# Transformer layer with attention, retention, gated mixing and convolutional feed-forward

A Trainium2 kernel in Tile, and a series of changes to it. Each change is traced through the code, then its result is given.

The kernel runs one layer over 1024 prompt columns and 32 sample columns, with activations kept transposed in `X` as high and low parts and most products formed by the three matmuls of `mm3`. Large projections use a seven-product block scheme: `in_pair` handles two 128-column weight blocks over two halves of the columns, keeps its sums in three PSUM banks, and queues a post-processing step in `PEND` that `flush` runs during the next half or after the pair. `sample` and `head` compute retention for the sample and prompt columns, `head` carrying a state from block to block, and `z_sums` and `load_z` prepare operands for the next projection. Loads go mostly through `nc.sync` and stores through `nc.gpsimd`, with intermediates in DRAM tiles. Tile orders reads and writes of every tile and gives out slots by tag; tag `T` serves the large [128, 1056] tiles.

## The inputs

The reference program's inputs, by name, type and shape:

~~~text
x_prompt: float32 [1, 1024, 1024]
x_sample: float32 [8, 4, 1024]
cache_k: float32 [1, 8, 128, 2, 64]
cache_v: float32 [1, 8, 128, 2, 64]
state_ret: float32 [1, 8, 4, 128, 256]
state_conv: float32 [1, 8, 2, 6144]
w_in: float32 [1, 1024, 5888]
attn_sinks: float32 [1, 8]
w_a_proj: float32 [1, 512, 1024]
w_r_proj: float32 [1, 1024, 1024]
w_o: float32 [1, 1024, 1024]
g_pre_mix: float32 [1, 1024]
g_post_mix: float32 [1, 1024]
g_pre_ffn: float32 [1, 1024]
g_post_ffn: float32 [1, 1024]
w_up: float32 [1, 1024, 6144]
conv_w: float32 [1, 3, 6144]
conv_b: float32 [1, 6144]
w_down: float32 [1, 3072, 1024]
~~~

## The kernel

This version passes the check below. Parts that the changes do not touch are left out, as marked.

~~~python
import itertools
import numpy as np
from contextlib import ExitStack
import concourse.bass as bass
import concourse.tile as tile
from concourse import mybir
from concourse.masks import make_identity
F32 = mybir.dt.float32
F32R = mybir.dt.float32r
U32 = mybir.dt.uint32
AF = mybir.ActivationFunctionType
ALU = mybir.AluOpType
AX = mybir.AxisListType
PSUM = bass.MemoryType.PSUM
DRAM = bass.MemoryType.DRAM
P = 128
D = 1024
KD = D // P
SEQ = 1024
NB = 8
DB, DS = 8, 4
NS = DB * DS
T = NS + SEQ
SMP = 8
CHUNKS = [(0, 288), (288, 384), (672, 384)]
CTILES = [(8, 0, 1), (2, 3, 4), (5, 6, 7)]
LCHUNKS = [(0, 416), (416, 384), (800, 256)]
LTILES = [(8, 0, 1, 2), (3, 4, 5), (6, 7)]
PAST = 4096
DFF = 3072
F2 = 2 * DFF
NPAIR = DFF // P
SLICE = 4
EPS = 1e-6
NEG = -1e30
Q0, K0, V0, QR0, KR0, VR0, GR0, GA0, GM0 = (
    0, 512, 640, 768, 1280, 1792, 2816, 3840, 4864)
GAMMA = [1.0 - 2.0 ** (-5 - h) for h in range(4)]
DK_SCALE = 128.0 ** -0.5
def rows(tt):
    return NS if tt == SMP else P
def cols(tt):
    return slice(0, NS) if tt == SMP else slice(NS + P * tt, NS + P * tt + P)
def constants():
    f = np.float32
    pos = np.concatenate([np.tile(PAST + np.arange(DS), DB), np.arange(SEQ)]).astype(f)
# ... lines 47 to 54 left out
    th = (pos[None, :] * ang[:, None]).astype(f)
    rcos, rsin = np.cos(th).astype(f), np.sin(th).astype(f)
    rsin[0::2] *= f(-1)
    i = np.arange(P)
    up = np.zeros((P, 2, P), np.uint32)
# ... lines 60 to 62 left out
    smask = np.full((P, T), NEG, f)
    dmask = np.zeros((P, 4, 2, P), f)
    oeps = np.ones((P, 2, 4), f)
    kdec = np.zeros((P, 2, 4), f)
# ... lines 67 to 74 left out
    for h in range(4):
        g = np.float64(GAMMA[h])
        dmask[:, h, 0, :] = np.where(i[:, None] <= i[None, :],
                                     (g ** -(i + 1.0) * DK_SCALE)[:, None], 0)
        oeps[:, 0, h] = EPS * g ** (-2.0 * (i + 1.0))
# ... lines 80 to 83 left out
        for r in range(P):
            j = r % NS
            dmask[r, h, 1, j:(j // DS + 1) * DS] = g ** -(j % DS + 1.0) * DK_SCALE
    return dict(acos=acos, asin=asin, rcos=rcos, rsin=rsin, up=up, tri=tri, smask=smask,
                dmask=dmask, oeps=oeps, kdec=kdec, bm=bm)
A_SHUF = [i + 8 if i < 8 else (i - 8 if i < 16 else i) for i in range(32)]
R_SHUF = [i ^ 1 for i in range(32)]
NPRE = 3
N_T = 16
A11, A12, A22, S1, S2, S3, S4 = range(7)
PORD = (A11, A12, S2, S3, A22, S1, S4)
HW = T // 4
ROWS_A22 = [(0, NS), (NS, P), (NS + P, HW - NS - P), (2 * HW + 8, P), (2 * HW + 8 + P, P)]
ROWS_S4 = [(HW, P), (HW + P, P), (2 * HW - 8, 16)]
LASTP = [(0, 136, [(3 * HW, 8), (3 * HW + 8, P)]), (136, 128, [(3 * HW + 136, P)])]
NU = 6 * DB
UW = NU + 2 + SEQ
def trunk(ctx, tc, I, O):
    nc = tc.nc
    mult, add, sub = ALU.mult, ALU.add, ALU.subtract
    V, S, G, TE = nc.vector, nc.scalar, nc.gpsimd, nc.tensor
    ld, st = nc.sync, nc.gpsimd
    def pool(name, bufs=1, stack=None, side="right", **kw):
        if stack is not None:
            kw.update(side=side, reuse_waits="tile")
        return (stack or ctx).enter_context(tc.tile_pool(name=name, bufs=bufs, **kw))
    w_in, w_up, w_down = I["w_in"][0], I["w_up"][0], I["w_down"][0]
    w_o, w_a, w_r = I["w_o"][0], I["w_a_proj"][0], I["w_r_proj"][0]
    xp, xs_in = I["x_prompt"][0], I["x_sample"].rearrange("b t d -> (b t) d")
    dram = pool("dram", space=DRAM)
    gm_d = dram.tile([2 * KD, P, T], F32, name="gm_d")
    a_d = dram.tile([KD, P, T], F32, name="a_d")
    z_d = dram.tile([4, P, 7, 2, HW], F32, name="z_d")
    r_d = dram.tile([4, 1, P, KD, 2 * P], F32, name="r_d")
    new_d = dram.tile([2, NS, P], F32, name="new_d")
    qk_d = dram.tile([4, 2, P, T], F32, name="qk_d")
    gr_d = dram.tile([4, 2, P, T], F32, name="gr_d")
    v_d = dram.tile([4, NB + 1, P, 256], F32, name="v_d")
    x2_d = dram.tile([NB + 1, P, D], F32, name="x2_d")
    h_d = dram.tile([NPAIR, P, T], F32, name="h_d")
    t_d = dram.tile([NPAIR // 2, P, 4, 2, HW], F32, name="t_d")
    s_d = dram.tile([4, 3, P, KD, 2 * P], F32, name="s_d")
# ... lines 126 to 132 left out
    def ppool(name, bufs, stack):
        return pool(name, bufs, stack=stack, side="left", space=PSUM)
    def small_pools():
        return [ppool(n, b, ps_stack) for n, b in (("pmm", 2), ("pa", 3), ("pb", 2), ("pc1", 1))]
    pmm, pa, pb, pc1 = small_pools()
    def TT(name, shape=(P, T), dt=F32):
        return tpool.tile(list(shape), dt, name=name, tag="T")
    rt_stack, ph_stack, sm_stack = (ExitStack() for _ in range(3))
    rpool = pool("rpool", 3, stack=rt_stack)
    def RT(name):
        return rpool.tile([P, 384], F32, name=name, tag="rope")
    def pin(ins):
        tc.keep_in_program_order(ins)
    PIN = [False]
    def pinned(ins):
        if PIN[0]:
            pin(ins)
    def psum(pl, tag, dt=F32):
        return pl.tile([P, 512], dt, name="ps_" + tag, tag=tag)
    def ps_mm():
        return psum(pmm, "mm")
    def ps_a(dt=F32):
        return psum(pa, "a", dt)
    def ps_b(dt=F32):
        return psum(pb, "b", dt)
    def ps_c(dt=F32):
        return psum(pc1, "c", dt)
    def ps_8(j=0):
        return psum(p8, "mt"[j])
    def ps_t():
        return ps_8(1)
    ident = cst.tile([P, P], F32, name="ident")
    make_identity(nc, ident)
    mhalf = cst.tile([P, 16], F32, name="mhalf")
    G.memset(mhalf, -0.5)
    X = (xpool.tile([P, KD, T], F32R, name="xh"), xpool.tile([P, KD, T], F32R, name="xl"))
    def f32(ap):
        return ap.bitcast(F32)
    def ew(eng, out, in0, in1, op):
        if eng is V:
            pinned(V.scalar_tensor_tensor(out=out, in0=in0, scalar=1.0, in1=in1, op0=mult, op1=op))
        else:
            eng.tensor_tensor(out=out, in0=in0, in1=in1, op=op)
    def split(hi, lo, src, eng=None):
        pinned(S.copy(out=hi, in_=src))
        ew(eng or V, lo, src, f32(hi), sub)
    def weights(k, n, parts, where=None, eng=None, later=None):
        raw = wraw.tile([P, k, n], F32, name="w_raw", tag="raw")
        for dst, src in parts:
            ld.dma_start(out=dst(raw), in_=src)
        if where is not None:
            tag = {"tag": "T"} if where is tpool else {"bufs": 2}
            hi = where.tile([P, k, n], F32R, name="w_hiT", **tag)
            lo = where.tile([P, k, n], F32R, name="w_loT", **tag)
        else:
            hi = wsp.tile([P, k, n], F32R, name="w_hi", tag="hi")
            lo = wsp.tile([P, k, n], F32R, name="w_lo", tag="lo")
        if later is not None:
            later.append(lambda: pinned(S.copy(out=hi, in_=raw)))
            later.append(lambda: ew(eng or V, lo, raw, f32(hi), sub))
            return hi, lo
# ... lines 194 to 196 left out
    def wcols(w, c0, n, r0=0, k=KD, **kw):
        src = w[r0:r0 + k * P, c0:c0 + n].rearrange("(k p) n -> p k n", p=P)
        return weights(k, n, [(lambda r: r, src)], **kw)
    def mm3(ps, wh, wl, xh, xl, start, stop, **kw):
        TE.matmul(ps, wh, xh, start=start, stop=False, **kw)
        TE.matmul(ps, wh, xl, start=False, stop=False, **kw)
        TE.matmul(ps, wl, xh, start=False, stop=stop, **kw)
    def sample_cols(t):
        for i in range(2):
            G.tensor_copy(out=t[:, :, NS * i:NS * i + NS], in_=X[i][:, :, 0:NS])
    def actX(k, c0, n):
        return X[0][:, k, c0:c0 + n], X[1][:, k, c0:c0 + n]
    def gemm_chunk(w, act, c0, n, nk=KD, n0=0, ps=None):
        wh, wl = w
        ps = ps_mm() if ps is None else ps
        for k in range(nk):
            xh, xl = act(k, c0, n)
            mm3(ps[:, :n], wh[:, k, n0:n0 + P], wl[:, k, n0:n0 + P], xh, xl, k == 0, k == nk - 1)
        return ps[:, :n]
    def gemm(w, act, evac, nk=KD, n0=0):
        for ci, (c0, n) in enumerate(CHUNKS):
            evac(ci, c0, n, gemm_chunk(w, act, c0, n, nk, n0))
    def rsqrt_mean(ss, n, r, c, eps=EPS):
        ms = sml.tile([P, 16], F32, name="ms")
        pinned(V.tensor_scalar(out=ms[:r, :c], in0=ss, scalar1=1.0 / n, scalar2=eps, op0=mult, op1=add))
        rs = sml.tile([P, 16], F32, name="rs")
        G.tensor_tensor(out=rs[:r, :c], in0=ms[:r, :c], in1=mhalf[:r, :c], op=ALU.pow)
        return rs[:r, :c]
    def quad_sums(w, d, m, pt, kk, q, eng=None):
        eng = eng or V
        q = q[:, :, :2 * P]
        for u in range(2):
            r0, c0 = 1024 * pt + 512 * kk, (m + 4 * u) * P
            pin(ld.dma_start(out=q[:, :, u * P:u * P + P],
                             in_=w[r0:r0 + 512, c0:c0 + P].rearrange("(k p) n -> p k n", p=P)))
        a11, a12, a21, a22 = (q[:, r::2, u * P:u * P + P] for u in range(2) for r in range(2))
        ew(eng, a22, a21, a22, add)
        ew(V, a21, a11, a21, sub)
        ew(eng, a11, a22, a11, sub)
        ew(eng, a12, a12, a11, sub)
        st.dma_start(out=d[m, pt, :, 4 * kk:4 * kk + 4], in_=q)
    def down_sums(n, q, eng=None):
        quad_sums(w_down, s_d, n // 6, n // 2 % 3, n % 2, q, eng)
    def quad_weights(raw, w, d, p, c, pt):
# ... lines 241 to 249 left out
        hi = wsp.tile([P, KD, P], F32R, name="w_hi", tag="hi")
        lo = wsp.tile([P, KD, P], F32R, name="w_lo", tag="lo")
        split(hi, lo, raw)
        return hi, lo
    NSPL = [0]
    wx = {}
    def w_split(src, eng):
        NSPL[0] += 1
        if NSPL[0] % 7 == 0:
            t = wx["sum"].tile([P, 8, P], F32R, name="w7x")
        else:
            t = wsp.tile([P, 8, P], F32R, name="w7", tag=("hi", "lo")[NSPL[0] % 7 % 2])
        S.copy(out=t[:, 0:4], in_=src)
        ew(eng, t[:, 4:8], src, f32(t)[:, 0:4], sub)
        return t
    NRAW = [0]
    def pair_weights(w, c0, c1):
        r = []
        for c in (c0, c1):
            NRAW[0] += 1
            raw = (wx["raw"] if NRAW[0] % 3 == 0 else wraw).tile([P, KD, P], F32, name="w_raw", tag="raw")
            ld.dma_start(out=raw, in_=w[:, c:c + P].rearrange("(k p) n -> p k n", p=P))
            r.append(raw)
        return r[0][:, 0:4], r[0][:, 4:8], r[1][:, 0:4], r[1][:, 4:8]
    def pair_split(ws):
        a11, a12, a21, a22 = ws
        s1, s2 = [wx["sum"].tile([P, 4, P], F32, name="s%d" % q) for q in range(2)]
        yield w_split(a11, V)
        ew(V, s1, a21, a22, add)
        yield w_split(s1, V)
        ew(V, s2, s1, a11, sub)
        yield w_split(s2, V)
        yield w_split(a12, V)
        ew(V, a21, a11, a21, sub)
        yield w_split(a21, V)
        yield w_split(a22, V)
        ew(V, a12, a12, s2, sub)
        yield w_split(a12, V)
    def quad(j, r, half, a, b):
        c = (2 * j + half) * HW
        return [f32(x)[:, 4 * r:4 * r + 4, c + a:c + b] for x in X]
    def combos(j, a, b, tiles):
# ... lines 292 to 299 left out
        ew(V, t, t, b21[1], add)
    def t1(j, out, t2, eng):
        b22 = quad(j, 1, 1, 0, HW)
        ew(eng, out, b22[0], t2, sub)
        ew(eng, out, out, b22[1], add)
    def b12_X(j):
        c = (2 * j + 1) * HW
        return X[0][:, 0:4, c:c + HW], X[1][:, 0:4, c:c + HW]
    def xop(ex, p, j, k):
        if (p, j) in ex:
            return ex[p, j][0][:, k], ex[p, j][1][:, k]
        r, half = {A11: (0, 0), A12: (1, 0), S1: (0, 1), S4: (1, 1)}[p]
        c = (2 * j + half) * HW
        return X[0][:, 4 * r + k, c:c + HW], X[1][:, 4 * r + k, c:c + HW]
# ... lines 314 to 366 left out
    def load_x(dst, tt):
        return ld.dma_start(out=dst, in_=xs_in if tt == SMP else xp[tt * P:(tt + 1) * P, :])
# ... lines 369 to 378 left out
    def bcast(vec, name):
        t = TT(name, (P, D))
        ld.dma_start(out=t, in_=vec.partition_broadcast(P))
        return t
# ... lines 383 to 390 left out
    def norm_load(tt):
        xt = (TT("xt", (P, D)) if tt in (SMP, 0, 1) else p0.tile([P, D], F32, name="xt", bufs=2))[:rows(tt)]
        pin(load_x(xt, tt))
        return xt
    def norm_square(xt):
        n = xt.shape[0]
        xn = p0.tile([P, D], F32, name="xn", bufs=3)[:n]
        ss = sml.tile([P, 1], F32, name="ss")[:n]
        pinned(S.activation(xn, xt, AF.Square, accum_out=ss))
        return xn, ss
    def norm_scale(xn, xt, r, g, n=slice(0, D)):
        pinned(V.scalar_tensor_tensor(out=xn[:, n], in0=xt[:, n], scalar=r, in1=g, op0=mult, op1=mult))
    def norm_in(tt, xt=None):
        n = rows(tt)
        xt = norm_load(tt) if xt is None else xt
        xn, ss = norm_square(xt)
        norm_scale(xn, xt, rsqrt_mean(ss, D, n, 1), g_pre[:n])
        PIN[0] = False
        to_X(xn, tt, ps_a)
    attp = pool("attp", 1, stack=at_stack)
    p0 = pool("p0", 1, stack=ph_stack)
    g_row = p0.tile([1, D], F32, name="g_row")
    one = p0.tile([1, P], F32, name="one")
# ... lines 414 to 417 left out
    g_pre = p0.tile([P, D], F32, name="g_pre")
# ... lines 419 to 422 left out
    kv8 = attp.tile([P, 2, 2, P], F32, name="kv8")
    kT8 = attp.tile([P, NS], F32, name="kT8")
    qs8 = attp.tile([P, 2, 4, NS], F32, name="qs8")
# ... lines 426 to 460 left out
    def q_weights(j, **kw):
        def src(c0):
            return w_in[:, c0:c0 + 64].rearrange("(k p) n -> p k n", p=P)
        return weights(KD, P, [(lambda r: r[:, :, 0:64], src(64 * j)),
                               (lambda r: r[:, :, 64:128], src(256 + 64 * j))], **kw)
# ... lines 466 to 491 left out
    def gain(hf):
        pin(S.copy(out=g_pre[:, hs[hf]], in_=gps[hf]))
# ... lines 494 to 525 left out
    def AT(name, shape, dt=F32, **kw):
        return ap.tile(list(shape), dt, name=name, **kw)
# ... lines 528 to 552 left out
    def attn_pair(jp, blk):
# ... lines 554 to 568 left out
        negm = sml.tile([P, 4], F32, name="negm")
        V.tensor_reduce(out=negm, in_=comb, axis=AX.X, op=ALU.max, negate=True)
        den = sml.tile([P, 4], F32, name="den")
# ... lines 572 to 588 left out
        for v in range(2):
            ops = [(vS[v][:, blk - 1, :], ph), (dS[v][:, blk - 1, :], pc)] if blk else [(vS[v][:, 0, :], ph)]
            for i, (w, pr) in enumerate(ops):
                for s in range(2):
                    TE.matmul(po[:, v], w, pr[:, s, 2 * v:2 * v + 2, :],
                              start=i == 0 and s == 0, stop=i == len(ops) - 1 and s == 1)
            a, b = halves[v], halves[1 - v]
            S.copy(out=tmp[a], in_=po[b, v])
            V.tensor_tensor(out=tmp[a], in0=po[a, v], in1=tmp[a], op=add)
        for jj in range(2):
            split(qS[2 * jp + jj][0][:, c], qS[2 * jp + jj][1][:, c], tmp[:, jj])
    for j in range(2, 4):
        qS.append([TT("qS%d%d" % (j, v), dt=F32R) for v in range(2)])
    for blk in range(NB):
        attn_pair(0, blk)
# ... lines 604 to 606 left out
    for blk in range(NB):
        attn_pair(1, blk)
    smask, cvt, ckT = TT("smask"), TT("cvt", (P, DB, P)), TT("ckT", (P, DB * P))
    ld.dma_start(out=smask, in_=I["smask"])
    ld.dma_start(out=cvt, in_=I["cache_v"][0].rearrange("b r k d -> r b (k d)"))
# ... lines 612 to 615 left out
    for v in range(2):
        sc = TT("sc", (P, T + 1))
        lq = qs8[:, v].rearrange("p g t -> p (g t)")
        for c0, n, rhs in ((0, 512, ckT[:, 0:512]), (512, 512, ckT[:, 512:]), (SEQ, NS, kT8)):
# ... lines 620 to 623 left out
        negm = sml.tile([P, 1], F32, name="negm8")
        V.tensor_reduce(out=negm, in_=sc, axis=AX.X, op=ALU.max, negate=True)
        den = sml.tile([P, 4], F32, name="den")[:, :1]
        S.activation(sc, sc, AF.Exp, bias=negm, accum_out=den)
        V.reciprocal(out=den, in_=den)
        V.tensor_scalar(out=sc, in0=sc, scalar1=den, scalar2=None, op0=mult)
        pT = AT("pT", (P, DB, P), tag="pc", bufs=2)
        for q in range(2):
# ... lines 632 to 644 left out
    for j in range(4):
        split(qS[j][0][:, 0:NS], qS[j][1][:, 0:NS], o8[:, NS * j:NS * j + NS])
    for h in range(1, 4):
        project_v(h, x8v)
# ... lines 649 to 654 left out
    pb = ppool("pb", 2, ps_stack)
    wx["sum"], wx["raw"] = pool("wsum", 1, stack=sm_stack), wraw
    p2 = pool("p2", 1, stack=ph_stack)
    def quarters(t):
        return t.rearrange("p (k x) -> p k x", k=4)
    def actA(k, c0, n):
        return qS[k][0][:, c0:c0 + n], qS[k][1][:, c0:c0 + n]
    def attn_proj(mm):
        def src(r0):
            return w_a[r0:r0 + 256, 256 * mm:256 * mm + 256].rearrange("(g d) n -> d g n", d=64)
        w = weights(4, 256, [(lambda r: r[0:64], src(0)), (lambda r: r[64:128], src(256))])
        for half in range(2):
            y = p2.tile([P, T], F32, name="y_a", bufs=2)
            for c0, n in CHUNKS[1:] + CHUNKS[:1]:
                S.copy(out=y[:, c0:c0 + n], in_=gemm_chunk(w, actA, c0, n, 4, half * P, ps_a()))
            st.dma_start(out=gm_d[2 * mm + half], in_=y)
    ex1 = {}
    def x_sums(j):
        b12 = b12_X(j)
        t2, t3, t, u1 = tiles = [p2.tile([P, 4, HW], F32, name="ts%d" % q) for q in range(4)]
        combos(j, 0, HW, tiles[:3])
        t1(j, u1, t2, V)
        split(*b12, u1)
        for p, src in ((S2, t2), (S3, t3), (A22, t)):
            ex1[p, j] = [TT("ex", (P, 4, HW), F32R) for _ in range(2)]
            split(*ex1[p, j], src)
    for mm in range(4):
        attn_proj(mm)
# ... lines 683 to 686 left out
    def ST(name, shape, dt=F32, **kw):
        return rp.tile(list(shape), dt, name=name, **kw)
    def of_half(d, j):
        return d.rearrange("i p t -> p i t")[:, :, 2 * HW * j:2 * HW * (j + 1)]
    def both(t):
        return t.rearrange("p (i c) -> p i c", i=2)
    def post_qk(h):
        def post(j, o):
            c, d = (t[:, 2 * HW * j:2 * HW * (j + 1)] for t in (rcos, rsin))
            for i in range(2):
                sh, x = ST("sh", (P, 2 * HW)), both(o)[:, i]
                V.stream_shuffle(sh, x, R_SHUF)
                ew(G, x, x, c, mult)
                ew(V, sh, sh, d, mult)
                ew(G, x, x, sh, add)
            st.dma_start(out=of_half(qk_d[h], j), in_=both(o))
        return post
    def post_gate(h):
        def post(j, o):
            S.activation(o, o, AF.Silu)
            st.dma_start(out=of_half(gr_d[h], j), in_=both(o))
        return post
    def post_ga(m):
        def post(j, o):
            y = ST("zt", (P, T), bufs=2)
            ld.dma_start(out=both(y), in_=of_half(gm_d[m:m + 2], j))
            S.activation(o, o, AF.Sigmoid)
            ew(V, o, o, y, mult)
            st.dma_start(out=of_half(a_d[m:m + 2], j), in_=both(o))
        return post
    def post_gm(m):
        def post(j, o):
            st.dma_start(out=of_half(gm_d[KD + m:KD + m + 2], j), in_=both(o))
        return post
    pairs = [(QR0 + P * h, KR0 + P * h, post_qk(h)) for h in range(4)]
    pairs += [(GR0 + 256 * h, GR0 + 256 * h + P, post_gate(h)) for h in range(4)]
    pairs += [(GA0 + m * P, GA0 + m * P + P, post_ga(m)) for m in range(0, KD, 2)]
    pairs += [(GM0 + m * P, GM0 + m * P + P, post_gm(m)) for m in range(0, KD, 2)]
    def in_ahead(n):
        ws = pair_split(pair_weights(w_in, *pairs[n][:2]))
        return itertools.chain([next(ws) for _ in range(NPRE)], ws)
    PW, PEND = [in_ahead(0)], []
    def in_pair(n):
        ws, post, ops = PW[0], pairs[n][2], {}
        for j in range(2):
            o = TT("pair")
            c11, c12, c21, c22 = (o[:, HW * i:HW * i + HW] for i in range(4))
            bk = [psum(pq, "q%d" % b)[:, :HW] for b in range(3)]
            for p in (A11, S1, S2, A12, S3, A22, S4):
                t = ops[p] = next(ws) if j == 0 else ops[p]
                ps = bk[{A11: 0, A12: 0, S2: 1, S3: 1, A22: 1, S1: 2, S4: 2}[p]]
                if p == S2:
                    if n == j == 0:
                        TE.matmul(ps, t[:, 0], xop(ex1, p, j, 0)[0], start=True, stop=True)
                    S.copy(out=ps, in_=bk[0])
                for k in range(4):
                    xh, xl = xop(ex1, p, j, k)
                    mm3(ps, t[:, k], t[:, 4 + k], xh, xl, p in (A11, S1) and k == 0, k == 3,
                        skip_group_check=p not in (A11, S1))
                if p == S2:
                    flush()
                if p in (A12, S1, S2, A22):
                    S.copy(out={A12: c11, S1: c22, S2: c12, A22: c21}[p], in_=ps)
                elif p != A11:
                    c = c22 if p == S3 else c12
                    V.tensor_tensor(out=c, in0=ps, in1=c, op=add)
            if j == 1 and n + 1 < len(pairs):
                PW[0] = in_ahead(n + 1)
            PEND.append((post, j, o))
    def flush():
        while PEND:
            post, j, o = PEND.pop(0)
            post(j, o)
    rcos, rsin = ST("rcos", (P, T)), ST("rsin", (P, T))
    ld.dma_start(out=rcos, in_=I["rcos"])
    ld.dma_start(out=rsin, in_=I["rsin"])
    oeps = wx["sum"].tile([P, 2, 4], F32, name="oeps")
    kdec = wx["sum"].tile([P, 2, 4], F32, name="kdec")
# ... lines 765 to 769 left out
    QD = 2 * NS + DS
    q8d = [q8[:, NS * i:NS * i + QD * DB].rearrange("p (b x) -> p b x", x=QD)[:, :, 0:DS]
           for i in range(2)]
    z8 = wx["sum"].tile([P, 4, 2, NS], F32, name="z8")
    def rep(a):
        return a.rearrange("p (o t) -> p o t", o=1).broadcast_to([P, 4, NS])
    def finish(po, n, s, h):
        ssq = sml.tile([P, 1], F32, name="ss")[:n]
        o = ST("o", (P, 256), bufs=2)[:n]
        S.activation(o, po[:n, :256], AF.Square, accum_out=ssq)
        r = rsqrt_mean(ssq, 256, n, 1, oeps[:n, s, h:h + 1])
        S.mul(o, po[:n, :256], r)
        return o
    def turn(ps, o):
        n = o.shape[0]
        for e in range(2):
            TE.transpose(ps[:, 256 + e * P:256 + e * P + n], o[:, e * P:(e + 1) * P], ident[:n, :n])
        return ps[:, 256:512].rearrange("p (e t) -> p e t", e=2)[:, :, :n]
    def sample(h):
        gS = float(GAMMA[h] ** 4)
        dm = ST("dm", (P, P), bufs=2)
        ld.dma_start(out=dm, in_=I["dmask"][:, h, 1])
        qk8 = ST("qk8", (P, 2, NS), bufs=2)
        ld.dma_start(out=qk8, in_=qk_d[h].rearrange("i p t -> p i t")[:, :, :NS])
        vs = ST("vs8", (P, 256))[:NS]
        ld.dma_start(out=vs, in_=v_d[h, SMP, :NS])
        r8 = ST("r8", (P, 2, P), bufs=2)
        for i in range(2):
            S.copy(out=r8[:, i, :].rearrange("p (o t) -> p o t", o=4), in_=rep(qk8[:, i]))
        v8 = ST("v8", (P, 256), F32R, bufs=2)
        S.copy(out=v8[0:32], in_=vs)
        S.copy(out=v8[64:96], in_=vs)
        V.tensor_tensor(out=v8[32:64], in0=vs, in1=f32(v8)[0:32], op=sub)
        V.tensor_tensor(out=v8[96:128], in0=vs, in1=f32(v8)[0:32], op=sub)
        ps = ps_a()
        TE.matmul(ps[:, :P], r8[:, 1, :], r8[:, 0, :], start=True, stop=True)
        TE.transpose(ps[:, P:2 * P], r8[:, 1, :], ident)
        t8 = ST("t8", (P, 2, P))
        V.tensor_tensor(out=t8[:, 0], in0=ps[:, :P], in1=dm, op=mult)
        S.mul(t8[:, 1], ps[:, P:2 * P], kdec[:, 1, h:h + 1])
        h8 = ST("h8", (P, 2, P), F32R)
        S.copy(out=h8[:, 0:2], in_=t8)
        V.tensor_tensor(out=h8[64:, 0:2], in0=t8[64:], in1=f32(h8)[64:, 0:2], op=sub)
        split(*q8d, qk8[:, 0].rearrange("p (b t) -> p b t", t=DS))
        pt = ps_b()
        po = pt[:2 * NS, :256]
        TE.matmul(po, h8[:, 0, 0:2 * NS], v8, start=True, stop=False)
        for bb in range(0, DB, 2):
            s0 = ST("s0", (P, 2, 256), bufs=2)
            ld.dma_start(out=s0, in_=I["state_ret"][0, bb:bb + 2, h].rearrange("b k e -> k b e"))
            s0s = ST("s0s", (P, 2, 2, 256), F32R)
            split(s0s[:, 0], s0s[:, 1], s0)
            for b in range(2):
                q = q8[:, 2 * NS * (bb + b):2 * NS * (bb + b + 1)]
                for s in range(2):
                    TE.matmul(po, q, s0s[:, s, b], start=False, stop=bb + b == DB - 1 and s == 1)
            pk = ps_a()
            for b in range(2):
                kb = ST("kb", (P, P), F32R, bufs=2)
                V.tensor_scalar(out=kb, in0=f32(h8)[:, 1], scalar1=bm[:, bb + b:bb + b + 1],
                                scalar2=None, op0=mult)
                TE.matmul(pk[:, 256 * b:256 * b + 256], kb, v8, start=True, stop=True)
            V.scalar_tensor_tensor(out=s0, in0=s0, scalar=gS,
                                   in1=pk.rearrange("p (b e) -> p b e", b=2), op0=mult, op1=add)
            st.dma_start(out=O["ret_sample"][0, bb:bb + 2, h].rearrange("b k e -> k b e"), in_=s0)
        os8 = ST("o", (P, 256), bufs=2)[:NS]
        S.copy(out=os8, in_=po[NS:2 * NS])
        V.tensor_tensor(out=os8, in0=po[0:NS], in1=os8, op=add)
        S.copy(out=z8[:, h], in_=turn(pt, finish(os8, NS, 1, h)))
    for h in range(4):
        in_pair(h)
        flush()
        sample(h)
    in_pair(4)
    flush()
    for nm in "kv":
        pin(st.dma_start(out=O[nm + "_sample"][0].rearrange("b r k d -> b r (k d)")[:, 0:P - DS, :],
                         in_=I["cache_" + nm][0].rearrange("b r k d -> b r (k d)")[:, DS:P, :]))
    ph_stack.close()
    rp = pool("rp", 1, stack=ph_stack)
    def halves_of(t):
        return t.rearrange("p (j x c) -> p j x c", j=2, x=2)
    def z_sums(h, z, j):
        b11, b12, b21, b22 = (z[:, HW * i:HW * i + HW] for i in range(4))
        t1, t2, t3, t4 = (q[:, i] for q in (quarters(ST("zt", (P, T), bufs=2)),) for i in range(4))
        ew(V, t1, b12, b11, sub)
        ew(V, t3, b22, b12, sub)
        ew(V, t2, b22, t1, sub)
        ew(V, t4, b21, t2, sub)
        for i, t in enumerate((t1, t2, t3, t4)):
            st.dma_start(out=z_d[h, :, 3 + i, j], in_=t)
        if h < 3:
            st.dma_start(out=z_d[h, :, 0, j], in_=b11)
            st.dma_start(out=z_d[h, :, 1, j], in_=b21)
        st.dma_start(out=z_d[h, :, 2, j], in_=b22)
    zlast = []
    def head(h):
        gL = float(GAMMA[h] ** 128)
        dm = ST("dm", (P, P))
        ld.dma_start(out=dm, in_=I["dmask"][:, h, 0])
        gt = []
        for j in range(2):
            gt.append(TT("z"))
            ld.dma_start(out=both(gt[j]), in_=of_half(gr_d[h], j))
        g = both(gt[0])[:, :, 0:NS]
        V.tensor_tensor(out=g, in0=g, in1=z8[:, h], op=mult)
        if h == 3:
            zlast.extend(gt)
        state = sts = qk2 = None
        for tt in range(NB):
            if tt % 2 == 0:
                qk2 = ST("qk2", (P, 2, 2 * P), bufs=2)
                c = NS + P * tt
                ld.dma_start(out=qk2, in_=qk_d[h].rearrange("i p t -> p i t")[:, :, c:c + 2 * P])
            q, k = (qk2[:, i, P * (tt % 2):P * (tt % 2) + P] for i in range(2))
            raw = ST("v_raw", (P, 256), bufs=2)
            ld.dma_start(out=raw, in_=v_d[h, tt])
            vt = ST("vt", (P, 2, 256), F32R, bufs=2)
            vh, vl = vt[:, 0], vt[:, 1]
            split(vh, vl, raw)
            ps = ps_a()
            TE.matmul(ps[:, :P], k, q, start=True, stop=True)
            TE.transpose(ps[:, P:2 * P], k, ident)
            s32 = ST("s32", (P, P))
            V.tensor_tensor(out=s32, in0=ps[:, :P], in1=dm, op=mult)
            sT = ST("sT", (P, 2, P), F32R, bufs=2)
            split(sT[:, 0], sT[:, 1], s32)
            kt = ST("kt", (P, 2, P), F32R, bufs=2)
            S.mul(kt[:, 0], ps[:, P:2 * P], kdec[:, 0, h:h + 1])
            V.scalar_tensor_tensor(out=kt[:, 1], in0=ps[:, P:2 * P], scalar=kdec[:, 0, h:h + 1],
                                   in1=f32(kt)[:, 0], op0=mult, op1=sub)
            pt = ps_b()
            po = pt[:, :256]
            mm3(po, sT[:, 0], sT[:, 1], vh, vl, True, tt == 0)
            if tt:
                qs = ST("qs", (P, 2, P), F32R)
                split(qs[:, 0], qs[:, 1], q)
                mm3(po, qs[:, 0], qs[:, 1], sts[:, 0], sts[:, 1], False, True)
            pk = ps[:, 256:]
            mm3(pk, kt[:, 0], kt[:, 1], vh, vl, True, True)
            ns_ = ST("state", (P, 256), bufs=2)
            if tt:
                V.scalar_tensor_tensor(out=ns_, in0=state, scalar=gL, in1=pk, op0=mult, op1=add)
            else:
                V.tensor_copy(out=ns_, in_=pk)
            state = ns_
            if tt < NB - 1:
                sts = ST("sts", (P, 2, 256), F32R, bufs=2)
                split(sts[:, 0], sts[:, 1], state)
            else:
                st.dma_start(out=O["ret_prompt"][0, 0, h], in_=state)
            tr_ = turn(pt, finish(po, P, 0, h))
            a = NS + P * tt
            while a < NS + P * tt + P:
                j = a // (2 * HW)
                b = min(NS + P * tt + P, 2 * HW * (j + 1))
                g = both(gt[j])[:, :, a - 2 * HW * j:b - 2 * HW * j]
                V.tensor_tensor(out=g, in0=tr_[:, :, a - NS - P * tt:b - NS - P * tt], in1=g, op=mult)
                a = b
            if tt < 3:
                q_ = quarters(ST("zt", (P, T), bufs=2))
                down_sums(20 + h, q_, G) if tt == 2 else quad_sums(w_r, r_d, h, 0, tt, q_, G)
            if tt in (4, NB - 1):
                z_sums(h, gt[tt // 5], tt // 5)
    for h in range(4):
        head(h)
        if h < 3:
            in_pair(5 + h)
            flush()
    for n in range(8, len(pairs) - 1):
        in_pair(n)
    ZP = [(r, j, half) for j in range(2) for half in range(2) for r in range(2)]
    ZN = [0, 1, 2, 3, 4, 5, 6, 7, 0, 1, 2, 3, 6, 7]
    def z_place(n):
        r, j, half = ZP[ZN[n]]
        c = (2 * j + half) * HW
        return [x[:, 4 * r:4 * r + 4, c:c + HW] for x in X]
    def load_z(n, raw):
        if n >= 2 * len(PORD):
            return
        p, j = PORD[n // 2], n % 2
        op = {A11: 0, A12: 1, S4: 2, S1: 3, S2: 4, S3: 5, A22: 6}[p]
        nk = 3 if p in (A11, A12) else 4
        ins = st.dma_start(out=raw[:, :nk], in_=z_d[:nk, :, op, j].rearrange("k p c -> p k c"))
        if n < 4:
            pin(ins)
        split(*(x[:, :nk] for x in z_place(n)), raw[:, :nk])
        if nk == 3:
            split(*(x[:, 3] for x in z_place(n)), zlast[j][:, 2 * HW * op:2 * HW * op + HW])
    in_pair(len(pairs) - 1)
    flush()
    for n in range(4):
        load_z(n, quarters(ST("zt", (P, T), bufs=2)) if n < 2 else TT("z_raw", (P, 4, HW)))
    ph_stack.close()
    sm_stack.close()
    ps_stack.close()
    tr = pool("tr", 1, stack=tr_stack)
    wop = pool("wop", 1, stack=ph_stack)
    gpool = pool("apool", 2, stack=ph_stack)
    p8 = ppool("p8", 4, ps_stack)
    Gr = [TT("Gr%d" % m) for m in range(KD)]
    def load_zt(n):
        load_z(n, tr.tile([P, 4, HW], F32, name="t%d" % (n % 3)))
    for n in range(4, 8):
        load_zt(n)
    def merge(m, half):
        ga = [gpool.tile([P, 2, HW], F32, name=q) for q in ("g_in", "a_in")]
        for t, d in zip(ga, (gm_d[KD + m], a_d[m])):
            ld.dma_start(out=t, in_=halves_of(d)[:, :, half])
        S.activation(ga[0], ga[0], AF.Sigmoid)
        v = halves_of(Gr[m])[:, :, half]
        V.tensor_tensor(out=v, in0=v, in1=ga[0], op=mult)
        V.tensor_tensor(out=v, in0=v, in1=ga[1], op=add)
    def z_done(p, m, j, ps):
# ... lines 984 to 986 left out
        elif p == A12:
            S.copy(out=c11, in_=ps)
        elif p == S2:
            V.tensor_tensor(out=c12, in0=ps, in1=c22, op=add)
        elif p in (S3, S1):
# ... lines 992 to 994 left out
        else:
            V.tensor_tensor(out=c12, in0=ps, in1=c12, op=add)
        if j and p in (A12, A22, S1, S4):
            u, half = {A12: (0, 0), A22: (1, 0), S1: (1, 1), S4: (0, 1)}[p]
            merge(m + 4 * u, half)
    def merged_to_X(half):
        for j in range(2):
            c = (2 * j + half) * HW
            for k in range(KD):
                split(X[0][:, k, c:c + HW], X[1][:, k, c:c + HW], Gr[k][:, c:c + HW])
    def z_weights(n):
        return quad_weights(wraw.tile([P, KD, P], F32, name="w_raw", tag="raw"), w_r, r_d, PORD[n // 2],
                            n % 2, 0)
    wo, zb = [], {}
    wnext = z_weights(0)
    for pi, p in enumerate(PORD):
        first = p not in (A12, S3, S4)
        for c in range(2):
            hi, lo = wnext
            if 2 * pi + c + 1 < 2 * len(PORD):
                wnext = z_weights(2 * pi + c + 1)
            for e in range(2):
                for j in range(2):
# ... lines 1018 to 1021 left out
                    for k in range(4):
                        mm3(ps, hi[:, 4 * e + k], lo[:, 4 * e + k], zh[:, k], zl[:, k],
                            first and k == 0, k == 3, skip_group_check=not first)
                    z_done(p, 2 * c + e, j, ps)
        for n in {0: (8, 9), 1: (10, 11), 3: (12, 13)}.get(pi, ()):
# ... lines 1027 to 1029 left out
        for m in {0: (0,), 1: (1,), 2: (2,), 3: (3, 4), 4: (5,), 5: (6,), 6: (7,)}.get(pi, ()):
            wo.append(weights(1, D, [(lambda r: r[:, 0], w_o[m * P:(m + 1) * P, :])],
                              [wop, wop, tpool, tpool, tpool, tpool, tpool, None][m]))
    merged_to_X(1)
    g_post = bcast(I["g_post_mix"][0], "g_post")
    g_ffn = bcast(I["g_pre_ffn"][0], "g_ffn")
    xs8 = TT("ms8", (P, KD, 2 * NS), F32R)
    sample_cols(xs8)
    J1B = NS + 7 * P - 3 * HW
    raws = {j: [tr.tile([P, 4, HW], F32, name="t%d" % q) for q in range(3)] for j in range(1)}
    for tt in [0, 4, SMP, 1, 2, 3, 5, 6, 7]:
        r_ = rows(tt)
        xt = TT("xt2", (P, D))[:r_]
        load_x(xt, tt)
        c = cols(tt)
        o = TT("o_t", (P, D))[:r_]
        ms = TT("m_t", (P, D))[:r_] if tt == SMP else None
        s2 = sml.tile([P, 2], F32, name="s2")[:r_]
        pss = []
# ... lines 1049 to 1072 left out
        s1 = sml.tile([P, 1], F32, name="ss")[:r_]
# ... lines 1074 to 1086 left out
    u3p.tile([P, 208], F32, name="below_u", bufs=1)
    fup = pool("fup", 2, stack=f_stack, side="left")
    ex = {(p, j): [e[:, i] for e in (epool.tile([P, 2, 4, HW], F32R, name="ex%d%d" % (p, j), tag="ex"),) for i in range(2)]
          for p, j in ((S2, 0), (S3, 0), (A22, 0), (S2, 1), (S3, 1), (A22, 1))}
    wx["sum"], wx["raw"] = wsum, u3p
    def extra(j, a, b):
        t2, t3, t = [x[:, :, a:b] for x in raws[j]]
        for p, src in ((S2, t2), (S3, t3), (A22, t)):
            split(ex[p, j][0][:, :, a:b], ex[p, j][1][:, :, a:b], src)
    fconst = fcp.tile([P, 1056], F32, name="fconst")
# ... lines 1097 to 1101 left out
    def smp(a):
        return a.rearrange("p (b t) -> p b t", t=DS)
    def u_dst(u, g, j, half):
        a = (2 * j + half) * HW
        return u[:, g, NU + 2 + max(a - NS, 0):NU + 2 + a + HW - NS]
    def u_tile(i):
        u = fup.tile([P, 2, UW], F32, name="u_ext")
        us = u[:, :, :NU].rearrange("p g (b x) -> p g b x", x=6)
        G.memset(u[:, :, NU:NU + 2], 0.0)
        for g in range(2):
            G.tensor_copy(out=us[:, g, :, 0:2], in_=csn[:, g, i, :].rearrange("p (b w) -> p b w", w=2))
        return u, us
    def evict(u, us, g, j, half, ps):
        if j == half == 0:
            S.copy(out=us[:, g, :, 2:6], in_=smp(ps[:, :NS]))
            ps = ps[:, NS:]
        S.copy(out=u_dst(u, g, j, half), in_=ps)
    ahead = {}
    def prepare(i):
        ws = pair_split(pair_weights(w_up, i * P, (NPAIR + i) * P))
        u, us = u_tile(i)
        ahead[i] = itertools.chain([next(ws) for _ in range(NPRE)], ws), u, us
    def pair(i):
        ws, u, us = ahead.pop(i)
        def after(p):
            for n in LOADS.get(p, ()):
                load_h(n)
# ... lines 1129 to 1131 left out
    XS = []
# ... lines 1133 to 1137 left out
    NH = 6 * len(PORD)
    def load_h(n):
# ... lines 1140 to 1149 left out
        raw = tr.tile([P, 4, HW], F32, name="t%d" % (n % 3))[:, :nk]
# ... lines 1151 to 1155 left out
    def conv(i, u, us):
# ... lines 1157 to 1160 left out
        for g in range(2):
            c = fp.tile([P, T], F32, name="c_out", bufs=3)
# ... lines 1163 to 1182 left out
        t23, t41 = (tr.tile([P, 4, HW], F32, name="t%d" % q) for q in range(2))
# ... lines 1184 to 1201 left out
    raws[1] = [tr.tile([P, 4, HW], F32, name="t%d" % q) for q in range(3)]
    tmp = fp.tile([P, T], F32, name="c_out", bufs=3).rearrange("p (k x) -> p k x", k=4)
# ... lines 1204 to 1211 left out
    LOADS = {A11: (0, 1), S1: (2, 3), A12: (4, 5), S4: (6, 7)}
# ... lines 1213 to 1215 left out
    for i in range(len(plain), NPAIR):
# ... lines 1217 to 1222 left out
        if i < NPAIR - 2:
            down_sums(i - 2, tr.tile([P, 4, HW], F32, name="t2"))
        done = u
    def down_weights(p, c, pt):
        raw = (wraw if p == A11 and c == 0 else fd).tile([P, KD, P], F32, name="w_raw", tag="raw", bufs=2 if p == A11 and c == 0 else 4)
        return quad_weights(raw, w_down, s_d, p, c, pt)
# ... lines 1229 to 1237 left out
    acc = {m: fd.tile([P, T], F32, name="acc%d" % m) for m in (4, 5, 6, 7, 0, 1, 2, 3)}
    def load_x2(r0, n):
        x2 = fd.tile([P, D], F32, name="x2", bufs=3)[:n]
        src = x2_d[SMP, :NS] if r0 == 0 else x2_d.rearrange("t p d -> (t p) d")[r0 - NS:r0 - NS + n]
        ld.dma_start(out=x2, in_=src)
        return x2
    def final(r0, n, x2, end=False):
        dst = ys if r0 == 0 else O["y_prompt"][0, r0 - NS:r0 - NS + n]
        y = fp.tile([P, D], F32, name="y", tag="c_out", bufs=3)[:n]
        s2 = sml.tile([P, 2], F32, name="s2")[:n]
# ... lines 1248 to 1267 left out
    def norm(n, end=False):
        for _ in range(n):
            i = rdone[0]
            rdone[0] += 1
            final(*rws[i], x2s[i], end)
            if i + 3 < len(rws):
                x2s.append(load_x2(*rws[i + 3]))
    def C(m, u, j, half):
        c = (2 * j + half) * HW
        return acc[m + 4 * u][:, c:c + HW]
    def finish(p, m, j, ps):
        c12, c22 = C(m, 0, j, 1), C(m, 1, j, 1)
        if p == A11:
            S.copy(out=c22, in_=ps)
        elif p == A12:
            S.copy(out=C(m, 0, j, 0), in_=ps)
        elif p == S2:
            V.tensor_tensor(out=c12, in0=ps, in1=c22, op=add)
        elif p in (S3, S1):
            V.tensor_tensor(out=c22, in0=ps, in1=c22, op=add)
        elif p == A22:
            V.tensor_tensor(out=C(m, 1, j, 0), in0=ps, in1=c22, op=add)
        if p in (S1, S4):
            V.tensor_tensor(out=c12, in0=ps, in1=c12, op=add)
# ... lines 1292 to 1308 left out
    for pi, p in enumerate(PORD[:-1]):
        if p == A22:
            g_pf = fd.tile([P, D], F32, name="g_pf")
# ... lines 1312 to 1344 left out
_INS = ["x_prompt", "x_sample", "cache_k", "cache_v", "state_ret", "state_conv", "w_in",
        "attn_sinks", "w_a_proj", "w_r_proj", "w_o", "g_pre_mix", "g_post_mix", "g_pre_ffn",
        "g_post_ffn", "w_up", "conv_w", "conv_b", "w_down"]
_OUTS = [("y_prompt", (1, 1024, 1024)), ("y_sample", (8, 4, 1024)),
# ... lines 1349 to 1352 left out
def build(arrays):
    import concourse.bacc as bacc
    nc = bacc.Bacc("TRN2", target_bir_lowering=False, num_devices=1)
    ins = {k: nc.dram_tensor("in_" + k, a.shape, mybir.dt.from_np(a.dtype),
                             kind="ExternalInput").ap() for k, a in arrays.items()}
    outs = {k: nc.dram_tensor("out_" + k, s, F32, kind="ExternalOutput").ap() for k, s in _OUTS}
# ... lines 1359 to 1371 left out
def lay_out(got):
    got["conv_prompt"] = got["conv_pT"].reshape(P, 2, F2 // P).transpose(1, 2, 0).reshape(1, 1, 2, F2)
    got["conv_sample"] = (got["conv_sT"].reshape(P, F2 // P, 2 * DB).transpose(2, 1, 0)
                          .reshape(1, DB, 2, F2))
    return tuple(np.ascontiguousarray(got[k]) for k in
                 ("y_prompt", "y_sample", "k_prompt", "v_prompt", "ret_prompt", "conv_prompt",
                  "k_sample", "v_sample", "ret_sample", "conv_sample"))
def kernel(**inputs):
    from concourse.bass_utils import run_bass_kernel_spmd
    arrays = lay_in(inputs)
    nc = build(arrays)
    r = run_bass_kernel_spmd(nc, [{"in_" + k: a for k, a in arrays.items()}], core_ids=[0])
    return lay_out({k: r.results[0]["out_" + k] for k, _ in _OUTS})
~~~

## The check

Each version is built for the chip and then run in the instruction-level simulator with its race detector on. The run must end, and the outputs must be finite and agree with the reference within bounds. A version can fail by a data race (a PSUM bank conflict among them), a semaphore race, a deadlock, NaN or inf, wrong values, a read of memory that it has not written, or a refusal by the build. The simulator fills memory that was never written with NaN and refuses most reads of bytes that still belong to an earlier tile. Tile gives a tile its slot at its first write; tiles of one tag take their slots in the order in which the code first writes them, while other ready work may be reordered; a deadlock over slots is found when the kernel is built.

## Change 1, to the kernel above

~~~diff
--- before.py
+++ after.py
@@ -690,15 +690,15 @@
         return d.rearrange("i p t -> p i t")[:, :, 2 * HW * j:2 * HW * (j + 1)]
     def both(t):
         return t.rearrange("p (i c) -> p i c", i=2)
+    def over(t, j):
+        return t[:, 2 * HW * j:2 * HW * (j + 1)].rearrange("p (i c) -> p i c", i=1).broadcast_to([P, 2, 2 * HW])
     def post_qk(h):
         def post(j, o):
-            c, d = (t[:, 2 * HW * j:2 * HW * (j + 1)] for t in (rcos, rsin))
-            for i in range(2):
-                sh, x = ST("sh", (P, 2 * HW)), both(o)[:, i]
-                V.stream_shuffle(sh, x, R_SHUF)
-                ew(G, x, x, c, mult)
-                ew(V, sh, sh, d, mult)
-                ew(G, x, x, sh, add)
+            sh = TT("sh")
+            V.stream_shuffle(sh, o, R_SHUF)
+            G.tensor_tensor(out=both(o), in0=both(o), in1=over(rcos, j), op=mult)
+            V.tensor_tensor(out=both(sh), in0=both(sh), in1=over(rsin, j), op=mult)
+            ew(G, o, o, sh, add)
             st.dma_start(out=of_half(qk_d[h], j), in_=both(o))
         return post
     def post_gate(h):
@@ -708,7 +708,7 @@
         return post
     def post_ga(m):
         def post(j, o):
-            y = ST("zt", (P, T), bufs=2)
+            y = TT("ya")
             ld.dma_start(out=both(y), in_=of_half(gm_d[m:m + 2], j))
             S.activation(o, o, AF.Sigmoid)
             ew(V, o, o, y, mult)
@@ -791,7 +791,7 @@
         ld.dma_start(out=dm, in_=I["dmask"][:, h, 1])
         qk8 = ST("qk8", (P, 2, NS), bufs=2)
         ld.dma_start(out=qk8, in_=qk_d[h].rearrange("i p t -> p i t")[:, :, :NS])
-        vs = ST("vs8", (P, 256))[:NS]
+        vs = ST("vs8", (P, 256), bufs=2)[:NS]
         ld.dma_start(out=vs, in_=v_d[h, SMP, :NS])
         r8 = ST("r8", (P, 2, P), bufs=2)
         for i in range(2):
@@ -851,7 +851,7 @@
         return t.rearrange("p (j x c) -> p j x c", j=2, x=2)
     def z_sums(h, z, j):
         b11, b12, b21, b22 = (z[:, HW * i:HW * i + HW] for i in range(4))
-        t1, t2, t3, t4 = (q[:, i] for q in (quarters(ST("zt", (P, T), bufs=2)),) for i in range(4))
+        t1, t2, t3, t4 = (q[:, i] for q in (ST("zt", (P, 4, HW), bufs=2),) for i in range(4))
         ew(V, t1, b12, b11, sub)
         ew(V, t3, b22, b12, sub)
         ew(V, t2, b22, t1, sub)
@@ -927,7 +927,7 @@
                 V.tensor_tensor(out=g, in0=tr_[:, :, a - NS - P * tt:b - NS - P * tt], in1=g, op=mult)
                 a = b
             if tt < 3:
-                q_ = quarters(ST("zt", (P, T), bufs=2))
+                q_ = ST("zt", (P, 4, HW), bufs=2)
                 down_sums(20 + h, q_, G) if tt == 2 else quad_sums(w_r, r_d, h, 0, tt, q_, G)
             if tt in (4, NB - 1):
                 z_sums(h, gt[tt // 5], tt // 5)
@@ -959,7 +959,7 @@
     in_pair(len(pairs) - 1)
     flush()
     for n in range(4):
-        load_z(n, quarters(ST("zt", (P, T), bufs=2)) if n < 2 else TT("z_raw", (P, 4, HW)))
+        load_z(n, ST("zt", (P, 4, HW), bufs=2) if n < 2 else TT("z_raw", (P, 4, HW)))
     ph_stack.close()
     sm_stack.close()
     ps_stack.close()
~~~

The change rotates both halves of a `pair` tile at once in `post_qk`, takes `sh` and the `post_ga` operand from tag `T` instead of `rp`, double-buffers `vs8`, and allocates `zt` in four-part shape. Two things are to be checked: whether tag `T` has a slot for `ya` beside `ex1`, `zlast` and the live `pair` tiles, and whether `over` gives both halves of `o` the columns of half `j`.

Tag `T` has `N_T = 16` slots. `xop` finds S2, S3 and A22 only in `ex1`, which keeps two tiles for each of three products and two halves, so 12 `ex` tiles live until the last `in_pair`. `head(3)` leaves two `z` tiles in `zlast` for `load_z`: 14. In `in_pair(8)` half 0 fills a `pair` tile and only appends its post to `PEND`: 15. Half 1 runs A11 and then S1, whose `S.copy` to `c22` first writes the second `pair` tile: 16. At S2 `flush()` runs the pending post, and `TT("ya")` needs a seventeenth slot.

The first `pair` tile is freed by the store after `ew(V, o, o, y, mult)`, which needs `ya`. The second is freed by its own post, whose `ya` comes after this one. The `ex` and `z` tiles wait for later pairs and `load_z`, and those pairs' tiles stand behind `ya` in the tag's order. The circle is closed.

`over` repeats columns 528j to 528j + 527 for both blocks of `both(o)`, so the second place holds, but the slots deadlock.

Verdict: it deadlocks.

Result: the version deadlocked.

~~~text
DeadlockException: Deadlock detected!
Tile ya_7729 (needed by I-7730, InstDMACopy from kernel.py::712) is waiting for a slot of tag 'T' of pool 'tpool' (bufs=16); all of that tag's slots are held by ex_3554, ex_3555, ex_3558, ex_3559, ex_3562, ex_3563, ex_3581, ex_3582, ex_3585, ex_3586, ex_3589, ex_3590, pair_7578, pair_7687, z_7168, z_7170.
Tile ps_q0_7919 (needed by I-7922, InstMatmult from kernel.py::201) is waiting for a slot of tag 'q0' of pool 'pq' (bufs=1); all of that tag's slots are held by ps_q0_7805.
Tile ps_q2_7921 (needed by I-7934, InstMatmult from kernel.py::201) is waiting for a slot of tag 'q2' of pool 'pq' (bufs=1); all of that tag's slots are held by ps_q2_7807.
[cut]
~~~

## Change 2, to the kernel above

~~~diff
--- before.py
+++ after.py
@@ -89,6 +89,7 @@
 A_SHUF = [i + 8 if i < 8 else (i - 8 if i < 16 else i) for i in range(32)]
 R_SHUF = [i ^ 1 for i in range(32)]
 NPRE = 3
+BLK = 10
 N_T = 16
 A11, A12, A22, S1, S2, S3, S4 = range(7)
 PORD = (A11, A12, S2, S3, A22, S1, S4)
@@ -725,6 +726,8 @@
     def in_ahead(n):
         ws = pair_split(pair_weights(w_in, *pairs[n][:2]))
         return itertools.chain([next(ws) for _ in range(NPRE)], ws)
+    FILL = [5, 8, 6, 9, 7, 10, 11, 12, 13, 14, 15]
+    NEXT = dict(zip([0, 1, 2, 3, 4] + FILL, [1, 2, 3, 4] + FILL + [None]))
     PW, PEND = [in_ahead(0)], []
     def in_pair(n):
         ws, post, ops = PW[0], pairs[n][2], {}
@@ -750,9 +753,10 @@
                 elif p != A11:
                     c = c22 if p == S3 else c12
                     V.tensor_tensor(out=c, in0=ps, in1=c, op=add)
-            if j == 1 and n + 1 < len(pairs):
-                PW[0] = in_ahead(n + 1)
+            if j == 1 and NEXT[n] is not None:
+                PW[0] = in_ahead(NEXT[n])
             PEND.append((post, j, o))
+            yield
     def flush():
         while PEND:
             post, j, o = PEND.pop(0)
@@ -836,12 +840,14 @@
         S.copy(out=os8, in_=po[NS:2 * NS])
         V.tensor_tensor(out=os8, in0=po[0:NS], in1=os8, op=add)
         S.copy(out=z8[:, h], in_=turn(pt, finish(os8, NS, 1, h)))
-    for h in range(4):
-        in_pair(h)
+    def run(n):
+        for _ in in_pair(n):
+            pass
+    for h in range(5):
+        run(h)
         flush()
-        sample(h)
-    in_pair(4)
-    flush()
+        if h:
+            sample(h - 1)
     for nm in "kv":
         pin(st.dma_start(out=O[nm + "_sample"][0].rearrange("b r k d -> b r (k d)")[:, 0:P - DS, :],
                          in_=I["cache_" + nm][0].rearrange("b r k d -> b r (k d)")[:, DS:P, :]))
@@ -851,7 +857,7 @@
         return t.rearrange("p (j x c) -> p j x c", j=2, x=2)
     def z_sums(h, z, j):
         b11, b12, b21, b22 = (z[:, HW * i:HW * i + HW] for i in range(4))
-        t1, t2, t3, t4 = (q[:, i] for q in (quarters(ST("zt", (P, T), bufs=2)),) for i in range(4))
+        t1, t2, t3, t4 = (q[:, i] for q in (ST("zt", (P, 4, HW), bufs=2),) for i in range(4))
         ew(V, t1, b12, b11, sub)
         ew(V, t3, b22, b12, sub)
         ew(V, t2, b22, t1, sub)
@@ -880,13 +886,12 @@
             if tt % 2 == 0:
                 qk2 = ST("qk2", (P, 2, 2 * P), bufs=2)
                 c = NS + P * tt
-                ld.dma_start(out=qk2, in_=qk_d[h].rearrange("i p t -> p i t")[:, :, c:c + 2 * P])
+                st.dma_start(out=qk2, in_=qk_d[h].rearrange("i p t -> p i t")[:, :, c:c + 2 * P])
             q, k = (qk2[:, i, P * (tt % 2):P * (tt % 2) + P] for i in range(2))
-            raw = ST("v_raw", (P, 256), bufs=2)
-            ld.dma_start(out=raw, in_=v_d[h, tt])
-            vt = ST("vt", (P, 2, 256), F32R, bufs=2)
+            vt = ST("vt", (P, 2, 256), F32R, bufs=4)
             vh, vl = vt[:, 0], vt[:, 1]
-            split(vh, vl, raw)
+            st.dma_start(out=f32(vl), in_=v_d[h, tt])
+            split(vh, vl, f32(vl))
             ps = ps_a()
             TE.matmul(ps[:, :P], k, q, start=True, stop=True)
             TE.transpose(ps[:, P:2 * P], k, ident)
@@ -914,7 +919,7 @@
                 V.tensor_copy(out=ns_, in_=pk)
             state = ns_
             if tt < NB - 1:
-                sts = ST("sts", (P, 2, 256), F32R, bufs=2)
+                sts = ST("sts", (P, 2, 256), F32R)
                 split(sts[:, 0], sts[:, 1], state)
             else:
                 st.dma_start(out=O["ret_prompt"][0, 0, h], in_=state)
@@ -928,16 +933,10 @@
                 a = b
             if tt < 3:
                 q_ = quarters(ST("zt", (P, T), bufs=2))
-                down_sums(20 + h, q_, G) if tt == 2 else quad_sums(w_r, r_d, h, 0, tt, q_, G)
+                down_sums(20 + h, q_) if tt == 2 else quad_sums(w_r, r_d, h, 0, tt, q_)
             if tt in (4, NB - 1):
                 z_sums(h, gt[tt // 5], tt // 5)
-    for h in range(4):
-        head(h)
-        if h < 3:
-            in_pair(5 + h)
-            flush()
-    for n in range(8, len(pairs) - 1):
-        in_pair(n)
+            yield
     ZP = [(r, j, half) for j in range(2) for half in range(2) for r in range(2)]
     ZN = [0, 1, 2, 3, 4, 5, 6, 7, 0, 1, 2, 3, 6, 7]
     def z_place(n):
@@ -950,16 +949,31 @@
         p, j = PORD[n // 2], n % 2
         op = {A11: 0, A12: 1, S4: 2, S1: 3, S2: 4, S3: 5, A22: 6}[p]
         nk = 3 if p in (A11, A12) else 4
-        ins = st.dma_start(out=raw[:, :nk], in_=z_d[:nk, :, op, j].rearrange("k p c -> p k c"))
+        ins = (ld if n < 4 else st).dma_start(out=raw[:, :nk], in_=z_d[:nk, :, op, j].rearrange("k p c -> p k c"))
         if n < 4:
             pin(ins)
         split(*(x[:, :nk] for x in z_place(n)), raw[:, :nk])
         if nk == 3:
             split(*(x[:, 3] for x in z_place(n)), zlast[j][:, 2 * HW * op:2 * HW * op + HW])
-    in_pair(len(pairs) - 1)
-    flush()
+    def fill():
+        for n in FILL:
+            yield from in_pair(n)
+    halves_left = fill()
+    done = 0
+    for h in range(4):
+        for i, _ in enumerate(head(h)):
+            while done < (8 * h + i + 1) * BLK // 16:
+                next(halves_left)
+                done += 1
+            if i == 7:
+                flush()
+    for done in range(done + 1, 2 * len(FILL)):
+        next(halves_left)
     for n in range(4):
         load_z(n, quarters(ST("zt", (P, T), bufs=2)) if n < 2 else TT("z_raw", (P, 4, HW)))
+    for _ in halves_left:
+        pass
+    flush()
     ph_stack.close()
     sm_stack.close()
     ps_stack.close()
~~~

The change makes `in_pair` and `head` generators, interleaves the pairs of `FILL` with the heads, delays each `sample`, and changes several queues and buffer counts. Two things are to be checked: whether tag `T` always has slots for `ex1`, the `z` tiles and the current and pending `pair` tiles, and whether the early `load_z` calls write only parts of `X` that the last half no longer reads.

`ex1` holds 12 of tag `T`'s `N_T = 16` slots and a head's `gt` two. A half writes its `pair` tile at S1 and flushes the pending post at S2, so one pending and one current tile make 16; `y` stays in `zt`. After block 7 `flush()` empties `PEND`, and the next head's `z` tiles take slots freed by the old head's `z_sums` at blocks 4 and 7. Its gates exist: 5, 10 and 15 halves are done after heads 0, 1 and 2, while pairs 5, 6 and 7 end with halves 2, 6 and 10.

After head 3 `done` is 20, and `range(21, 22)` runs half 21, pair 15 with j = 0. `load_z(0)` to `load_z(3)` take `ZP` entries 0 to 3, all with j = 0, and write `X` columns 0 to 527. Their two `z_raw` tiles find slots in tag `T`, since the last half no longer reads the six `ex1[p, 0]` tiles. The last half reads `ex1[p, 1]` or columns 528 to 1055. Half 21's reads stand earlier, so Tile makes the splits wait for them.

In `rp`, `vt` gains 4 KB per partition while `v_raw` and one `sts` give back 2 KB each.

Verdict: it passes the check.

Result: the version passed the check.

## Change 3, on top of change 2

~~~diff
--- before.py
+++ after.py
@@ -857,7 +857,7 @@
         return t.rearrange("p (j x c) -> p j x c", j=2, x=2)
     def z_sums(h, z, j):
         b11, b12, b21, b22 = (z[:, HW * i:HW * i + HW] for i in range(4))
-        t1, t2, t3, t4 = (q[:, i] for q in (ST("zt", (P, 4, HW), bufs=2),) for i in range(4))
+        t1, t2, t3, t4 = (q[:, i] for q in (quarters(ST("zt", (P, T), bufs=2)),) for i in range(4))
         ew(V, t1, b12, b11, sub)
         ew(V, t3, b22, b12, sub)
         ew(V, t2, b22, t1, sub)
@@ -872,7 +872,7 @@
     def head(h):
         gL = float(GAMMA[h] ** 128)
         dm = ST("dm", (P, P))
-        ld.dma_start(out=dm, in_=I["dmask"][:, h, 0])
+        st.dma_start(out=dm, in_=I["dmask"][:, h, 0])
         gt = []
         for j in range(2):
             gt.append(TT("z"))
@@ -886,12 +886,13 @@
             if tt % 2 == 0:
                 qk2 = ST("qk2", (P, 2, 2 * P), bufs=2)
                 c = NS + P * tt
-                st.dma_start(out=qk2, in_=qk_d[h].rearrange("i p t -> p i t")[:, :, c:c + 2 * P])
+                ld.dma_start(out=qk2, in_=qk_d[h].rearrange("i p t -> p i t")[:, :, c:c + 2 * P])
             q, k = (qk2[:, i, P * (tt % 2):P * (tt % 2) + P] for i in range(2))
-            vt = ST("vt", (P, 2, 256), F32R, bufs=4)
+            raw = ST("v_raw", (P, 256), bufs=2)
+            ld.dma_start(out=raw, in_=v_d[h, tt])
+            vt = ST("vt", (P, 2, 256), F32R, bufs=2)
             vh, vl = vt[:, 0], vt[:, 1]
-            st.dma_start(out=f32(vl), in_=v_d[h, tt])
-            split(vh, vl, f32(vl))
+            split(vh, vl, raw)
             ps = ps_a()
             TE.matmul(ps[:, :P], k, q, start=True, stop=True)
             TE.transpose(ps[:, P:2 * P], k, ident)
~~~

The change returns the `qk2` and value loads to `ld`, restores `v_raw` with two `vt` buffers and the `quarters` view in `z_sums`, and moves the `dm` load to `st`. Two things are to be checked: whether no load ahead of `qk2` or `v_raw` on `ld` waits for a slot that the same block must free, and whether `dm` is reloaded only after the previous head's last use.

Ahead of a block's `qk2` and `raw` on `ld` stand the head's `gt` loads, `quad_sums` loads of earlier blocks, and weight and `post_ga` loads of earlier halves. `gt` takes slots freed by the previous head's `z_sums` and by flushed posts. A `zt` load takes one of two slots, freed by an earlier user's store or, for the `y` of `post_ga`, by its multiply. `pair_weights` reloads its slots in half j = 1, after `next(ws) if j == 0` has drawn all seven splits of the old pair. `qk2` itself replaces the tile of four blocks before, `raw` the one of two blocks before. Every slot is freed by code that stands before the load, so no load waits for its own block.

`dm` has one slot, read eight times per head by the `s32` multiply. `enumerate(head(h))` is exhausted before `head(h + 1)` starts, so the eighth multiply precedes the new load and Tile holds that write until the read is over. That multiply needs the old `dm` and `ps`, fed by `qk2` on `ld`, and nothing behind the load on `nc.gpsimd`. `vt` gives back 4 KB and `v_raw` takes 2 KB, so the pool shrinks.

Verdict: it passes the check.

Result: the version passed the check.

## Change 4, on top of change 2

~~~diff
--- before.py
+++ after.py
@@ -840,14 +840,12 @@
         S.copy(out=os8, in_=po[NS:2 * NS])
         V.tensor_tensor(out=os8, in0=po[0:NS], in1=os8, op=add)
         S.copy(out=z8[:, h], in_=turn(pt, finish(os8, NS, 1, h)))
-    def run(n):
-        for _ in in_pair(n):
-            pass
-    for h in range(5):
-        run(h)
+    for h in range(4):
+        in_pair(h)
         flush()
-        if h:
-            sample(h - 1)
+        sample(h)
+    in_pair(4)
+    flush()
     for nm in "kv":
         pin(st.dma_start(out=O[nm + "_sample"][0].rearrange("b r k d -> b r (k d)")[:, 0:P - DS, :],
                          in_=I["cache_" + nm][0].rearrange("b r k d -> b r (k d)")[:, DS:P, :]))
@@ -857,7 +855,7 @@
         return t.rearrange("p (j x c) -> p j x c", j=2, x=2)
     def z_sums(h, z, j):
         b11, b12, b21, b22 = (z[:, HW * i:HW * i + HW] for i in range(4))
-        t1, t2, t3, t4 = (q[:, i] for q in (ST("zt", (P, 4, HW), bufs=2),) for i in range(4))
+        t1, t2, t3, t4 = (q[:, i] for q in (quarters(ST("zt", (P, T), bufs=2)),) for i in range(4))
         ew(V, t1, b12, b11, sub)
         ew(V, t3, b22, b12, sub)
         ew(V, t2, b22, t1, sub)
@@ -872,7 +870,7 @@
     def head(h):
         gL = float(GAMMA[h] ** 128)
         dm = ST("dm", (P, P))
-        ld.dma_start(out=dm, in_=I["dmask"][:, h, 0])
+        st.dma_start(out=dm, in_=I["dmask"][:, h, 0])
         gt = []
         for j in range(2):
             gt.append(TT("z"))
~~~

The change replaces the `run` loop by direct `in_pair(h)` calls, each followed by `flush` and `sample(h)`, restores the `quarters` view in `z_sums`, and loads `dm` from `st`. Two things are to be checked: whether the statement `in_pair(h)` carries out both halves of its pair before `sample(h)` reads `qk_d[h]`, and whether `PW[0]` holds pair 5's weights when `fill` starts.

`in_pair` contains `yield`, so the statement `in_pair(h)` builds a generator and executes none of its body. For pairs 0 to 4 no matmul is emitted and nothing enters `PEND`, so each `flush()` finds it empty. The `post` functions made by `post_qk(0)` to `post_qk(3)` and `post_gate(0)` never run: `qk_d` and `gr_d[0]` have no writer. `sample(h)` loads `qk8` from the first, and `head(0)` loads `gt` with `in_=of_half(gr_d[h], j)`. With no store to order them, each load is ready once its tile has a slot. `gt` lies in tag `T`, where the ten `pair` tiles that stood before it are now absent and 12 `ex` plus two `z` fit 16 slots, so the samples do not hold it back. Its whole [128, 2, 528] source is unwritten, hence NaN.

`PW[0]` advances only inside that body, so it still holds `in_ahead(0)` when `fill` starts, and pair 5 multiplies by pair 0's weights. This second fault gives finite wrong gates in `gr_d[1]`, read only by `head(1)`. The NaN in `gr_d[0]` enters `head(0)` first.

Verdict: it produces NaN or inf.

Result: the version produced NaN or inf.

~~~text
NonfiniteError: gr_d_63 has 135168 nan elements, 100%
~~~
